# A change to a kernel

A Trainium2 kernel in Tile. Each change is traced through the code before it is run; then its result is given, and at the end why.

## The inputs

From the reference program:

~~~python
D_MODEL = 1024
BATCH = 1
SEQ = 2048
DEPTH = 1
HEAD_DIM = 64
GLA_WIDTH = 3 * D_MODEL // 8
HGRN_WIDTH = 3 * D_MODEL // 8
MLSTM_WIDTH = D_MODEL - GLA_WIDTH - HGRN_WIDTH
GLA_HEADS = GLA_WIDTH // HEAD_DIM
GLA_DK = HEAD_DIM // 2
GLA_GATE_RANK = 16
GLA_GATE_TAU = 16.0
HGRN_HEADS = HGRN_WIDTH // HEAD_DIM
HGRN_DK = HEAD_DIM
MLSTM_HEADS = MLSTM_WIDTH // HEAD_DIM
MLSTM_CONV = 4
D_FF = 4 * D_MODEL
CHUNK = 64
EPS = 1e-6
IN_SPLITS = (GLA_HEADS * GLA_DK, GLA_HEADS * GLA_DK, GLA_WIDTH, GLA_GATE_RANK, GLA_WIDTH,
             HGRN_HEADS * HGRN_DK, HGRN_HEADS * HGRN_DK, HGRN_WIDTH, HGRN_WIDTH,
             2 * MLSTM_WIDTH, MLSTM_WIDTH, MLSTM_HEADS, MLSTM_HEADS, MLSTM_WIDTH)
D_IN = sum(IN_SPLITS)
IN_OFFSETS = tuple(int(o) for o in np.cumsum(IN_SPLITS)[:-1])
kernel_name = 'hybrid_gla_hgrn2_mlstm_adaln_trunk'
_first_inputs = setup_inputs
_narrow_inputs = setup_inputs
~~~

The reference program's inputs, by name, type and shape:

~~~text
x: float32 [1, 2048, 1024]
c: float32 [1, 1024]
w_ada: float32 [1, 1024, 6144]
b_ada: float32 [1, 6144]
norm_mix: float32 [1, 1024]
norm_mlp: float32 [1, 1024]
w_in: float32 [1, 1024, 3736]
gla_w_gate: float32 [1, 16, 192]
gla_b_gate: float32 [1, 192]
gla_norm: float32 [1, 64]
hgrn_lb_logits: float32 [1, 384]
hgrn_norm: float32 [1, 64]
mlstm_conv: float32 [1, 4, 512]
mlstm_gate_b: float32 [1, 8]
mlstm_norm: float32 [1, 256]
w_out: float32 [1, 1024, 1024]
w_ff1: float32 [1, 1024, 4096]
w_ff2: float32 [1, 4096, 1024]
final_norm: float32 [1024]
~~~

## The kernel

This version passes the check below. Parts that the changes do not touch are left out, as marked.

~~~python
import numpy as np
from contextlib import ExitStack
import concourse.bass as bass
from concourse import mybir
F32 = mybir.dt.float32
F32R = mybir.dt.float32r
AF = mybir.ActivationFunctionType
ALU = mybir.AluOpType
AX = mybir.AxisListType
PSUM = bass.MemoryType.PSUM
DRAM = bass.MemoryType.DRAM
P = 128
S = 2048
D = 1024
KT = D // P
TQ = 512
NQ = S // TQ
EPS = 1e-6
NEG = -1e30
GW, HW_, MW = 384, 384, 256
OFF = {}
_o = 0
for _n, _w in (("gq", 192), ("gk", 192), ("gv", 384), ("glow", 16), ("gout", 384),
               ("hq", 384), ("hf", 384), ("hi", 384), ("hout", 384),
               ("mqk", 512), ("mv", 256), ("mi", 4), ("mf", 4), ("mout", 256)):
    OFF[_n] = (_o, _w)
    _o += _w
D_IN = _o
GROUPS = [("f", (("hf", 0, 384),)),
          ("q", (("glow", 0, 16), ("mi", 0, 4), ("mf", 0, 4), ("hq", 0, 384))),
          ("conv", (("mqk", 0, 512),)),
          ("hout", (("hout", 0, 384),)),
          ("gout", (("gout", 0, 384),)),
          ("m", (("mout", 0, 256), ("mv", 0, 256))),
          ("gqk", (("gq", 0, 192), ("gk", 0, 192))),
          ("hi", (("hi", 0, 384),)),
          ("gv", (("gv", 0, 384),))]
GN = [sum(e - b for _, b, e in g) for _, g in GROUPS]
class _K:
    pass
def _chain(gens):
    for g in gens:
        yield from g
def _layout(inp):
    f = lambda n: np.asarray(inp[n])
    a = {}
    x = f("x")[0]
    xt = x.T
    a["xq"] = xt.reshape(KT, P, NQ, TQ).transpose(2, 0, 1, 3)
    a["wada"] = f("w_ada")[0].reshape(KT, P, 6, 4, 256).transpose(2, 3, 1, 0, 4)
    w_in = f("w_in")[0]
    for g, (_, names) in enumerate(GROUPS):
        cols = np.concatenate([w_in[:, OFF[n][0] + b:OFF[n][0] + e] for n, b, e in names], axis=1)
        a[f"wg{g}"] = cols.reshape(KT, P, GN[g]).transpose(1, 0, 2)
    a["wo"] = f("w_out")[0].reshape(KT, P, KT, P).transpose(2, 1, 0, 3)
    a["w1"] = f("w_ff1")[0].reshape(KT, P, 32, P).transpose(2, 1, 0, 3)
    a["w2"] = f("w_ff2")[0].reshape(8, 4, P, 4, 2, P).transpose(0, 3, 2, 4, 1, 5)
    col = lambda v: np.asarray(v).reshape(-1, P).T
    gains = np.concatenate([np.tile(f("gla_norm")[0], 6), np.tile(f("hgrn_norm")[0], 6),
                            f("mlstm_norm")[0]])
    conv = f("mlstm_conv")[0].reshape(4, 4, P).transpose(2, 1, 0).reshape(P, 16)
    a["pc"] = np.concatenate([col(f("c")[0]), col(f("b_ada")[0]), col(f("norm_mix")[0]),
                              col(f("norm_mlp")[0]), col(f("final_norm")), col(gains), conv], axis=1)
    a["lbr"] = f("hgrn_lb_logits")
    a["gateb"] = f("mlstm_gate_b")[0].reshape(2, 4).T
    a["wgate"] = np.concatenate([f("gla_w_gate")[0], f("gla_b_gate")], axis=0)
    a = {k: np.ascontiguousarray(v) for k, v in a.items()}
    j = np.arange(P)
    cst = np.zeros((P, 652), np.float32)
    cst[:, 0:128] = np.eye(P)
    cst[:, 128:256] = 1.0
    cst[:, 256:264] = (j[:, None] // 16 == np.arange(8)[None, :])
    cst[:, 264:392] = np.where(j[:, None] <= j[None, :], 0.0, NEG)
    for pr in range(2):
        cst[:, 392 + pr * 128:520 + pr * 128] = (j[:, None] % 32 == 2 * pr + j[None, :] // 64)
    cst[:, 648:652] = (j[:, None] // 32 == np.arange(4)[None, :])
    a["cst"] = cst
    return a
PC_C, PC_B, PC_NM, PC_NF, PC_FN, PC_G, PC_CV = 0, 8, 56, 64, 72, 80, 88
def trunk(ctx, tc, I, out, stage=9):
    nc = tc.nc
    V, A, G, T = nc.vector, nc.scalar, nc.gpsimd, nc.tensor
    dma = nc.sync.dma_start
    dma_m = G.dma_start
    dma_s = G.dma_start
    pool = lambda name, bufs=1, **k: ctx.enter_context(tc.tile_pool(name=name, bufs=bufs, **k))
    cp = pool("cp")
    dp = pool("dp", space=DRAM)
    psd = pool("psd", 4, space=PSUM)
    psm = pool("psm", 4, space=PSUM)
    mpx, ipx = ExitStack(), ExitStack()
    mpool = lambda name, bufs: mpx.enter_context(tc.tile_pool(name=name, bufs=bufs, side="right"))
    m1 = mpool("m1", 1)
    wp = pool("wp")
    ipool = ipx.enter_context(tc.tile_pool(name="ip", bufs=1))
    cst = cp.tile([P, 652], F32, name="cst")
    dma(out=cst, in_=I["cst"])
    ident = cst[:, 0:128]
    ones = cst[:, 128:256]
    bmask = cst[:, 256:264]
    cmask = cst[:, 264:392]
    pc = cp.tile([P, 104], F32, name="pc")
    dma(out=pc, in_=I["pc"])
    gateb = cp.tile([4, 2], F32, name="gateb")
    dma(out=gateb, in_=I["gateb"])
    wgate = cp.tile([17, 192], F32, name="wgate")
    dma(out=wgate, in_=I["wgate"])
    mod = cp.tile([P, 48], F32, name="mod")
    A1 = cp.tile([P, 16], F32, name="A1")
    cond = cp.tile([P, 8], F32, name="cond")
    epsb = cp.tile([P, 1], F32, name="epsb")
    V.memset(epsb, EPS)
    R = _K()
    R.zq = [dp.tile([TQ, 3, 576], F32, name=f"zq{q}") for q in range(NQ)]
    R.zv = [dp.tile([TQ, 1024], F32, name=f"zv{q}") for q in range(NQ)]
    R.zg = [dp.tile([TQ, 1024], F32, name=f"zg{q}") for q in range(NQ)]
    R.zm = [dp.tile([4, P, TQ], F32, name=f"zm{q}") for q in range(NQ)]
    gm = [cp.tile([P, 2, 128], F32, name=f"gm{i}") for i in range(NQ)]
    for t_ in gm:
        V.memset(t_, 0.0)
    def ahead():
        return tc.high_priority(offset=AHEAD)
    def mm(ps, l, r, start, stop):
        T.matmul(out=ps, lhsT=l, rhs=r, start=start, stop=stop)
    def ln_exp(after):
        with tc.issue_after(after.ins):
            p_ = A.preload_act_table_set("natural_log_exp_and_others")
        return tc.issue_after(p_.ins)
    def split(hi, lo, src):
        A.copy(out=hi, in_=src)
        V.tensor_tensor(out=lo, in0=src, in1=hi.bitcast(F32), op=ALU.subtract)
    def weights(src, n):
        with ahead():
            raw = wp.tile([P, 1024], F32, tag="raw", name="raw", bufs=2)
            r = raw[:, 0:n]
            dma(out=r, in_=src)
            wt = wp.tile([P, 2, 1024], F32R, tag="wt", name="wt", bufs=3)
            split(wt[:, 0, 0:n], wt[:, 1, 0:n], r)
        return wt[:, :, 0:n]
    def ring():
        return wp.tile([P, 2, TQ], F32R, tag="ht", name="ht", bufs=10)
    def m5(shape=(P, TQ)):
        return wp.tile(list(shape), F32, tag="m5", name="m5", bufs=4)
    def stat(tag, bufs):
        return wp.tile([P, TQ], F32, tag=tag, name=tag, bufs=bufs)
    def modulate(hi, lo, src, rs, a_, b_):
        V.scalar_tensor_tensor(out=src, in0=src, scalar=a_, in1=rs, op0=ALU.mult, op1=ALU.mult)
        A.activation(out=hi, in_=src, func=AF.Identity, bias=b_)
        V.scalar_tensor_tensor(out=lo, in0=src, scalar=b_, in1=hi.bitcast(F32), op0=ALU.add, op1=ALU.subtract)
    def sq_acc(sm, src, first):
        if first:
            return A.activation(out=sm, in_=src, func=AF.Square)
        sq = m5()
        last = A.activation(out=sq, in_=src, func=AF.Square)
        V.scalar_tensor_tensor(out=sm, in0=sm, scalar=EPS / 7 * KT, in1=sq, op0=ALU.add, op1=ALU.add)
        return last
    def newton(x, y, t, scale):
        V.tensor_scalar(out=x, in0=x, scalar1=scale, scalar2=EPS, op0=ALU.mult, op1=ALU.add)
        V.tensor_tensor(out=t, in0=y, in1=y, op=ALU.mult)
        V.scalar_tensor_tensor(out=t, in0=t, scalar=-0.5, in1=x, op0=ALU.mult, op1=ALU.mult)
        V.scalar_tensor_tensor(out=y, in0=t, scalar=1.5, in1=y, op0=ALU.add, op1=ALU.mult)
    def rstd(dst, sm, last):
        ps = psd.tile([P, 512], F32, tag="psd", name="ps_ms")
        mm(ps, ones, sm, True, True)
        with ln_exp(last):
            A.activation(out=dst, in_=ps, func=AF.Ln, scale=1.0 / D)
            A.activation(out=dst, in_=dst, func=AF.Exp, scale=-0.5)
        V.tensor_tensor(out=sm, in0=dst, in1=dst, op=ALU.mult)
        V.scalar_tensor_tensor(out=sm, in0=ps, scalar=-0.5 / D, in1=sm, op0=ALU.mult, op1=ALU.mult)
        V.scalar_tensor_tensor(out=dst, in0=sm, scalar=1.5, in1=dst, op0=ALU.add, op1=ALU.mult)
    ada_tags = ["blk", "zt"]
    def ada(m, c, on_pe=False):
        ws = []
        for k in range(0, KT, 2):
            ada_tags.append(ada_tags.pop(0))
            t = m1.tile([P, 2, 256], F32, tag=ada_tags[-1], name="ada_w", bufs=3 if ada_tags[-1] in ("blk", "zt") else 1)
            dma(out=t, in_=I["wada"][m, c, :, k:k + 2, :])
            ws.append(t)
        w = lambda k: ws[k // 2][:, k % 2, :]
        psc = psm.tile([P, 512], F32, tag="psm", name="ps_ada")
        if on_pe:
            for j in range(2):
                for k in range(KT):
                    mm(psc[:, j:j + 1], w(k)[:, 128 * j:128 * j + 128], cond[:, k:k + 1], k == 0, k == KT - 1)
        else:
            acc = m1.tile([P, 256], F32, tag="prod", name="ada_acc")
            V.tensor_scalar(out=acc, in0=w(0), scalar1=cond[:, 0:1], scalar2=None, op0=ALU.mult)
            for k in range(1, KT):
                V.scalar_tensor_tensor(out=acc, in0=w(k), scalar=cond[:, k:k + 1], in1=acc,
                                       op0=ALU.mult, op1=ALU.add)
            yield
            for j in range(2):
                mm(psc[:, j:j + 1], acc[:, 128 * j:128 * j + 128], ones[:, 0:1], True, True)
        o = 8 * m + 2 * c
        V.tensor_tensor(out=mod[:, o:o + 2], in0=psc[:, 0:2], in1=pc[:, PC_B + o:PC_B + o + 2], op=ALU.add)
        if m in (1, 4):
            oa, on = (0, PC_NM) if m == 1 else (8, PC_NF)
            V.scalar_tensor_tensor(out=A1[:, oa + 2 * c:oa + 2 * c + 2], in0=mod[:, o:o + 2], scalar=1.0,
                                   in1=pc[:, on + 2 * c:on + 2 * c + 2], op0=ALU.add, op1=ALU.mult)
        yield
    A.activation(out=cond, in_=pc[:, PC_C:PC_C + 8], func=AF.Sigmoid)
    V.tensor_tensor(out=cond, in0=cond, in1=pc[:, PC_C:PC_C + 8], op=ALU.mult)
    R.sd = [dp.tile([TQ, 576], F32, name=f"sd{q}") for q in range(NQ)]
    R.al = [dp.tile([4, 4, 128], F32, name=f"al{q}") for q in range(NQ)]
    R.zx = [dp.tile([P, KT, TQ], F32, name=f"zx{q}") for q in range(NQ)]
    SH = m1.tile([P, 3, 128], F32, name="SH")
    SG3 = m1.tile([P, 256], F32, name="SG3")
    SG4 = m1.tile([P, 128], F32, name="SG4")
    SC = m1.tile([P, 2, 130], F32, name="SC")
    zero = m1.tile([P, 384], F32R, name="zero")
    vaug = m1.tile([P, 4, 65], F32, name="vaug")
    mcar = m1.tile([4, 1], F32, name="mcar")
    Sd = m1.tile([P, 784], F32, name="Sd")
    for t_ in (SH, SG3, SG4, SC, mcar, Sd):
        G.memset(t_, 0.0)
    G.memset(vaug, 1.0)
    A.activation(out=zero, in_=cst[:, 0:384], func=AF.Copy, scale=0.0)
    def block_pass(q, s):
        c0 = (lambda g: 96 * g + 48 * s) if s < 2 else (lambda g: 384 + 48 * g)
        t = []
        for i in range(3):
            t.append(m1.tile([P, 16, 48], F32, tag="blk", name="blk", bufs=3))
            for g in range(4):
                src = R.zq[q][:, i, c0(g):c0(g) + 48].rearrange("(b t) c -> b t c", t=16)
                dma_m(out=t[i][32 * g:32 * g + 32], in_=src)
        prod = m1.tile([P, 16, 48], F32, tag="prod", name="prod")
        sdt = Sd
        s49 = sdt.rearrange("p (j x) -> p j x", x=49)
        yield
        for d in range(16):
            n = 16 - d
            if d:
                V.tensor_tensor(out=t[1][:, 0:n, :], in0=t[1][:, 0:n, :], in1=t[2][:, d:16, :], op=ALU.mult)
            V.tensor_tensor(out=prod[:, 0:n, :], in0=t[1][:, 0:n, :], in1=t[0][:, d:16, :], op=ALU.mult)
            V.tensor_reduce(out=s49[:, 0:n, d:d + 33:16],
                            in_=prod[:, 0:n, :].rearrange("p j (u c) -> p j u c", c=16),
                            op=ALU.add, axis=AX.X)
            yield 0.15 * n + 0.2
        s48 = sdt[:, 0:768].rearrange("p (j x) -> p j x", x=48)
        for g in range(4):
            o = (6 * g + 3 * s) * 16 if s < 2 else 384 + 48 * g
            dma_m(out=R.sd[q][:, o:o + 48].rearrange("(b j) x -> b j x", j=16), in_=s48[32 * g:32 * g + 32])
        yield
    def gates(q):
        g = gm[q]
        li, y = g[:, 0, :], g[:, 1, :]
        w = lambda n, c=128: m1.tile([P, c], F32, tag="g_" + n, name="g_" + n)
        al, mt, b, be, lf, sm = w("al"), w("mt", 129), w("b"), w("be"), w("lf"), w("sm", 6)
        last = A.activation(out=al, in_=y, func=AF.Abs)
        V.tensor_scalar(out=lf, in0=y, scalar1=0.0, scalar2=None, op0=ALU.min)
# ... lines 251 to 253 left out
        V.tensor_tensor(out=lf, in0=lf, in1=al, op=ALU.subtract)
        V.tensor_tensor_scan(out=b, data0=ones, data1=lf, initial=0.0, op0=ALU.mult, op1=ALU.add)
        V.memset(mt, 0.0)
        for n in range(4):
            r = slice(32 * n, 32 * n + 4)
            V.tensor_copy(out=mt[r, 0:1], in_=mcar if n == 0 else mt[32 * n - 32:32 * n - 28, 128:129])
            V.tensor_tensor_scan(out=mt[r, 1:129], data0=lf[r, :], data1=li[r, :], initial=mt[r, 0:1],
                                 op0=ALU.add, op1=ALU.max)
        V.tensor_copy(out=mcar, in_=mt[96:100, 128:129])
        yield
        V.tensor_tensor(out=al, in0=b, in1=mt[:, 1:129], op=ALU.subtract)
        V.tensor_tensor(out=be, in0=li, in1=b, op=ALU.subtract)
        for n in range(4):
            dma_m(out=R.al[q][n], in_=al[32 * n:32 * n + 4, :])
        ps = psm.tile([P, 512], F32, tag="psm", name="ps_g")
        tr = lambda i, t: T.transpose(out=ps[:, 128 * i:128 * i + 128], in_=t, identity=ident)
        tr(0, be)
        V.tensor_tensor(out=sm[:, 0:1], in0=b[:, 127:128], in1=mt[:, 128:129], op=ALU.subtract)
        V.tensor_tensor(out=sm[:, 1:2], in0=sm[:, 0:1], in1=mt[:, 0:1], op=ALU.add)
        with ln_exp(last):
            A.activation(out=al, in_=al, func=AF.Exp, bias=mt[:, 0:1])
# ... lines 275 to 277 left out
        V.tensor_scalar(out=lf, in0=lf, scalar1=0.125, scalar2=None, op0=ALU.mult)
        V.tensor_scalar(out=sm[:, 2:6], in0=cst[:, 648:652], scalar1=sm[:, 1:2], scalar2=None, op0=ALU.mult)
# ... lines 280 to 282 left out
        gT = m1.tile([P, 4, 4, 4], F32, tag="gT", name="gT", bufs=2)
        V.tensor_copy(out=gT, in_=ps.rearrange("p (i n x) -> p i n x", i=4, n=4)[:, :, :, 0:4])
        ps = psm.tile([P, 512], F32, tag="psm", name="ps_sc")
        for pr in range(2):
            mm(ps[:, 4 * pr:4 * pr + 4], cst[:, 392 + 128 * pr:520 + 128 * pr], sm[:, 2:6], True, True)
        sc = m1.tile([P, 2, 4], F32, tag="sc", name="sc", bufs=2)
        V.tensor_copy(out=sc, in_=ps[:, 0:8].rearrange("p (a c) -> p a c", a=2))
        R.gT, R.sc = gT, sc
        yield
    rows = lambda n: slice(128 * n, 128 * n + 128)
    def load_zt(q, n, L):
        L.zt = []
        for i in range(3):
            t = m1.tile([P, 576], F32, tag="zt", name="zt", bufs=3)
            dma_m(out=t, in_=R.zq[q][rows(n), i])
            L.zt.append(t)
    def load_v(q, n, L):
        L.v = m1.tile([P, 1024], F32, tag="v", name="v")
        dma_m(out=L.v, in_=R.zv[q][rows(n)])
    def load_qk(q, n, L):
        L.qk = m1.tile([P, 4, 128], F32, tag="mqk", name="mqk_t")
        dma_m(out=L.qk, in_=R.zm[q].rearrange("c p t -> p c t")[:, :, rows(n)])
    def load_al(q, n, L):
        L.al = m1.tile([P, 4, 128], F32, tag="alb", name="alb")
        dma_m(out=L.al, in_=R.al[q][n][None].to_broadcast([P, 4, 128]))
    def load_sd(q, n, L):
        L.sd = m1.tile([P, 576], F32, tag="sdt", name="sdt")
        dma_m(out=L.sd, in_=R.sd[q][rows(n)])
    def load_g(q, n, L):
        L.g = m1.tile([P, 1024], F32, tag="gate", name="gate")
        dma_m(out=L.g, in_=R.zg[q][rows(n)])
    def chunk(q, n, L, N):
        nxt = (lambda f: f(q, n + 1, N)) if N else (lambda f: None)
        pt = lambda nm: psm.tile([P, 512], F32, tag="psm", name=nm)
        X = m1.tile([P, 15, 128], F32, tag="X", name="X")
        cs = (0, 128, 256, 384, 448)
        for b4 in range(4):
            ps = pt("ps_t")
            ns = min(4, 15 - 4 * b4)
            for j in range(ns):
                i, ct = divmod(4 * b4 + j, 5)
                T.transpose(out=ps[:, 128 * j:128 * j + 128], in_=L.zt[i][:, cs[ct]:cs[ct] + 128], identity=ident)
            A.copy(out=X[:, 4 * b4:4 * b4 + ns, :], in_=ps[:, 0:128 * ns].rearrange("p (a c) -> p a c", c=128))
            yield
        Q, K, F = X[:, 0:5, :], X[:, 5:10, :], X[:, 10:15, :]
        Tt = m1.tile([P, 640], F32, tag="Tt", name="Tt")
        bl = lambda t, L_: t.rearrange("p a (n h l) -> p (a n) h l", h=2, l=L_)
        V.tensor_tensor(out=Q, in0=Q, in1=F, op=ALU.mult)
        Tl = F.rearrange("p a t -> p (a t)")
# ... lines 332 to 348 left out
        Q128 = m1.tile([P, 5, 128], F32, tag="Q128", name="Q128")
        K128 = m1.tile([P, 5, 128], F32, tag="K128", name="K128")
        t16 = Tl.rearrange("p (n h) -> p n h", h=2)
        Qv, Kv, Q32v = bl(Q, 16), bl(K, 16), bl(Q32, 16)
        K16 = m1.tile([P, 20, 16], F32, tag="K16", name="K16")
        K64 = m1.tile([P, 5, 64], F32, tag="K64", name="K64")
        Q64 = m1.tile([P, 5, 64], F32, tag="Q64", name="Q64")
        A.copy(out=K16, in_=Kv[:, :, 0, :])
        A.copy(out=Q32v[:, :, 0, :], in_=Qv[:, :, 0, :])
        V.tensor_tensor(out=Q32v[:, :, 1, :], in0=Qv[:, :, 1, :],
                        in1=t16[:, :, 0:1].to_broadcast([P, 20, 16]), op=ALU.mult)
        V.tensor_tensor(out=Kv[:, :, 0, :], in0=Kv[:, :, 0, :],
                        in1=t16[:, :, 1:2].to_broadcast([P, 20, 16]), op=ALU.mult)
        T32 = Tt[:, off:off + 20].rearrange("p (a c) -> p a c", c=4)
        V.tensor_tensor(out=Tt[:, off:off + 20], in0=t16[:, :, 0], in1=t16[:, :, 1], op=ALU.mult)
# ... lines 364 to 367 left out
        V.tensor_tensor(out=Tt[:, off:off + 10], in0=t32[:, :, 0], in1=t32[:, :, 1], op=ALU.mult)
        V.tensor_tensor(out=T128, in0=T64[:, :, 0], in1=T64[:, :, 1], op=ALU.mult)
        yield
        sc_ = lambda o, i, t, w: V.tensor_tensor(out=o, in0=i, in1=t.to_broadcast([P, 5, w]), op=ALU.mult)
        sc_(K64[:, :, 0:32], K[:, :, 0:32], T32[:, :, 1:2], 32)
        sc_(Q64[:, :, 32:64], Q32[:, :, 96:128], T32[:, :, 2:3], 32)
# ... lines 374 to 385 left out
        for o in range(2):
            r = slice(64 * o, 64 * o + 64)
            for i in range(2):
                mm(pqk[o][:, 128 * i:128 * i + 128], L.qk[r, 2 + i, :], L.qk[r, i, :], True, True)
        pe = L.al
        for h in range(4):
            V.scalar_tensor_tensor(out=pe[:, h, :], in0=L.al[:, h, :], scalar=gT[0][:, h:h + 1], in1=cmask,
                                   op0=ALU.add, op1=ALU.min)
        with ln_exp(last):
            A.activation(out=pe, in_=pe, func=AF.Exp)
# ... lines 396 to 402 left out
        kw = m1.tile([P, 4, 64], F32, tag="sq", name="kw")
        V.tensor_tensor(out=kw, in0=psk[:, 0:256].rearrange("p (h c) -> p h c", c=64),
                        in1=gT[3][:, :, None].to_broadcast([P, 4, 64]), op=ALU.mult)
        yield
        dsum = m1.tile([P, 12, 16], F32, tag="dsum", name="dsum")
        V.tensor_reduce(out=dsum[:, 0:6, :], in_=L.sd[:, 0:384].rearrange("p (h e t) -> p h t e", e=4, t=16),
                        op=ALU.add, axis=AX.X)
        sg = L.sd[:, 384:576].rearrange("p (h e t) -> p h e t", e=2, t=16)
        V.tensor_tensor(out=dsum[:, 6:12, :], in0=sg[:, :, 0, :], in1=sg[:, :, 1, :], op=ALU.add)
        td = m1.tile([P, 12, 8, 16], F32, tag="tm", name="td")
        for b_ in range(8):
# ... lines 414 to 416 left out
        for pr in range(2):
            mm(psi[:, 130 * pr:130 * pr + 130], L.qk[:, pr, :], SC[:, pr, :], True, True)
        hi_ = m1.tile([P, 4, 65], F32, tag="hi_", name="hi_")
        V.tensor_tensor(out=hi_, in0=psi[:, 0:260].rearrange("p (h c) -> p h c", c=65),
                        in1=gT[1][:, :, None].to_broadcast([P, 4, 65]), op=ALU.mult)
        psv = pt("ps_mv")
        for h in range(4):
            mm(psv[:, 65 * h:65 * h + 65], pe[:, h, :], vaug[:, h, :], True, True)
        V.tensor_tensor(out=hi_, in0=hi_, in1=psv[:, 0:260].rearrange("p (h c) -> p h c", c=65), op=ALU.add)
        psu = pt("ps_mu")
        for pr in range(2):
            mm(psu[:, 130 * pr:130 * pr + 130], kw[:, 2 * pr:2 * pr + 2, :].rearrange("p h c -> p (h c)"),
               vaug[:, 2 * pr:2 * pr + 2, :].rearrange("p h c -> p (h c)"), True, True)
        for h in range(4):
            pr, r, c = h // 2, slice(64 * (h % 2), 64 * (h % 2) + 64), 65 * (h % 2)
            V.scalar_tensor_tensor(out=SC[r, pr, c:c + 65], in0=SC[r, pr, c:c + 65],
                                   scalar=sc[r, pr, n:n + 1], in1=psu[r, 130 * pr + c:130 * pr + c + 65],
                                   op0=ALU.mult, op1=ALU.add)
        yield
        nxt(load_qk)
        nxt(load_al)
        st = m1.tile([P, 56], F32, tag="st40", name="st40")
        den, mu, ss, rs = st[:, 0:4], st[:, 4:8], st[:, 8:24], st[:, 24:40]
        V.scalar_tensor_tensor(out=den, in0=hi_[:, :, 64], scalar=-1.0, in1=hi_[:, :, 64],
                               op0=ALU.mult, op1=ALU.max)
        V.tensor_tensor(out=den, in0=den, in1=gT[2], op=ALU.max)
        V.reciprocal(out=den, in_=den)
        h_ = hi_[:, :, 0:64]
        V.tensor_tensor(out=h_, in0=h_, in1=den[:, :, None].to_broadcast([P, 4, 64]), op=ALU.mult)
        V.tensor_reduce(out=mu, in_=h_, op=ALU.add, axis=AX.X)
        V.tensor_scalar(out=mu, in0=mu, scalar1=1.0 / 64, scalar2=None, op0=ALU.mult)
        V.tensor_tensor(out=h_, in0=h_, in1=mu[:, :, None].to_broadcast([P, 4, 64]), op=ALU.subtract)
        sq = m1.tile([P, 6, 64], F32, tag="sq", name="sq")
        A.activation(out=sq[:, 0:4, :], in_=h_, func=AF.Square)
        V.tensor_reduce(out=ss[:, 12:16], in_=sq[:, 0:4, :], op=ALU.add, axis=AX.X)
        yield
        heads = [(h // 2, 64 * (h % 2), 64) for h in range(6)] + \
                [(3, 32 * h, 32) for h in range(4)] + [(4, 64 + 32 * h, 32) for h in range(2)]
        at_of = {}
        for hs in ((0, 2, 4), (1, 3, 5), (6,), (7,), (8, 10), (9, 11)):
# ... lines 457 to 459 left out
            r = slice(r0, r0 + kk)
            mm(ps[:, 0:128 * nh], zero[r, 0:128], zero[r, 0:128 * nh], True, False)
            for j, hd in enumerate(hs):
                ct = heads[hd][0]
                o = 128 * j
                mm(ps[0:64, o + 64:o + 128], K64[r, ct, :], Q64[r, ct, :], False, False)
                for a in (0, 64):
                    mm(ps[a:a + 32, o + a + 32:o + a + 64], K[r, ct, a:a + 32], Q32[r, ct, a + 32:a + 64],
                       False, False)
                for b_ in range(4):
                    a = 32 * b_
                    mm(ps[a:a + 16, o + a + 16:o + a + 32], K16[r, 4 * ct + b_],
                       Q[r, ct, a + 16:a + 32], False, j == nh - 1)
            at = td[:, hs[0]:hs[-1] + 1:2].rearrange("p a b c -> p a (b c)")
            V.tensor_tensor(out=at, in0=ps[:, 0:128 * nh].rearrange("p (a c) -> p a c", a=nh), in1=at, op=ALU.add)
            for hd in hs:
                at_of[hd] = td[:, hd].rearrange("p b c -> p (b c)")
            yield
        ps1, ps2 = pt("ps_k1"), pt("ps_k2")
        ku = m1.tile([P, 640], F32, tag="ku", name="ku")
        for ct in range(5):
            T.transpose(out=(ps1[:, 128 * ct:128 * ct + 128] if ct < 4 else ps2[:, 0:128]), in_=K128[:, ct, :],
                        identity=ident)
        A.copy(out=ku[:, 0:512], in_=ps1)
# ... lines 484 to 486 left out
        for pr in range(3):
            mm(poh[:, 128 * pr:128 * pr + 128], Q128[:, pr, :], SH[:, pr, :], True, False)
            for h in (2 * pr, 2 * pr + 1):
                mm(poh[:, 64 * h:64 * h + 64], at_of[h], L.v[:, 384 + 64 * h:448 + 64 * h], False, h == 2 * pr + 1)
        psu = pt("ps_uh")
        for pr in range(3):
            mm(psu[:, 128 * pr:128 * pr + 128], ku[:, 128 * pr:128 * pr + 128],
               L.v[:, 384 + 128 * pr:512 + 128 * pr], True, True)
        for h in range(6):
            pr, r, c = h // 2, slice(64 * (h % 2), 64 * (h % 2) + 64), 64 * (h % 2)
            V.scalar_tensor_tensor(out=SH[r, pr, c:c + 64], in0=SH[r, pr, c:c + 64], scalar=T128[r, pr:pr + 1],
                                   in1=psu[r, 128 * pr + c:128 * pr + c + 64], op0=ALU.mult, op1=ALU.add)
        sq = m1.tile([P, 6, 64], F32, tag="sq", name="sq")
        A.activation(out=sq, in_=poh[:, 0:384].rearrange("p (h c) -> p h c", c=64), func=AF.Square)
        V.tensor_reduce(out=ss[:, 6:12], in_=sq, op=ALU.add, axis=AX.X)
# ... lines 502 to 520 left out
        sq = m1.tile([P, 6, 64], F32, tag="sq", name="sq")
        last = A.activation(out=sq, in_=pog[:, 0:384].rearrange("p (h c) -> p h c", c=64), func=AF.Square)
        V.tensor_reduce(out=ss[:, 0:6], in_=sq, op=ALU.add, axis=AX.X)
# ... lines 524 to 530 left out
    def chunk_out(q, n, L):
        pt = lambda nm: psm.tile([P, 512], F32, tag="psm", name=nm)
        poh, pog, h_, rs = L.parts
        hv = lambda t, o, k: t[:, o:o + 64 * k].rearrange("p (h c) -> p h c", c=64)
        mx = m1.tile([P, 1024], F32, tag="tm", name="mx")
# ... lines 536 to 541 left out
        V.tensor_tensor(out=hv(mx, 768, 4), in0=h_, in1=rs[:, 12:16, None].to_broadcast([P, 4, 64]), op=ALU.mult)
        V.tensor_tensor(out=mx, in0=mx, in1=L.g, op=ALU.mult)
# ... lines 544 to 557 left out
    def both(a, b):
        its = [a, b]
        while its:
            for g in list(its):
                try:
                    yield next(g)
                except StopIteration:
                    its.remove(g)
    def mix(q):
        Ls = [_K() for _ in range(4)]
        for f in (load_zt, load_qk, load_v):
            f(q, 0, Ls[0])
        yield from gates(q)
        load_al(q, 0, Ls[0])
        load_sd(q, 0, Ls[0])
        tail = iter(())
        for n in range(4):
            yield from both(chunk(q, n, Ls[n], Ls[n + 1] if n < 3 else None), tail)
            tail = chunk_out(q, n, Ls[n])
        yield from tail
    PASSES = ((0, 0), (0, 1), (1, 0))
    hist = cp.tile([P, 4, 3], F32, name="hist")
    V.memset(hist, 0.0)
    lb = ipool.tile([P, 2, 384], F32, name="lb")
    glT = ipool.tile([17, TQ], F32, name="glT")
    V.memset(glT, 1.0)
    def lower_bound():
        lbw = m1.tile([P, 384], F32, tag="prod", name="lbw")
        dma(out=lbw, in_=I["lbr"].to_broadcast([P, 384]))
        V.tensor_tensor(out=lbw, in0=lbw, in1=lbw, op=ALU.subtract)
        A.activation(out=lbw, in_=lbw, func=AF.Exp)
        V.reciprocal(out=lb[:, 1, :], in_=lbw)
        V.tensor_tensor(out=lbw, in0=lbw, in1=lb[:, 1, :], op=ALU.mult)
        V.tensor_tensor(out=lb[:, 0, :], in0=lbw, in1=lbw, op=ALU.subtract)
        V.tensor_scalar(out=lb[:, 1, :], in0=lb[:, 0, :], scalar1=-1.0, scalar2=1.0, op0=ALU.mult, op1=ALU.add)
    def load_x(q, k):
        xk = m5()
        dma(out=xk, in_=I["xq"][q, k])
        return xk
    def h_stats(xs):
        sm = stat("sm", 2)
        for k in range(KT):
            last = sq_acc(sm, xs(k), k == 0)
        rs = stat("rs", 1)
        rstd(rs, sm, last)
        return rs
    def h_k(k, xk, rs):
        ht = ring()
        modulate(ht[:, 0], ht[:, 1], xk, rs, A1[:, k:k + 1], mod[:, k:k + 1])
        return ht
    def inproj(q, hts, nxt):
        zq, zv, zg = R.zq[q], R.zv[q], R.zg[q]
        st_ = lambda n, tag="st", bufs=3: ipool.tile([P, n], F32, tag=tag, name=tag, bufs=bufs)
        def silu(out, src):
            A.activation(out=out, in_=src, func=AF.Sigmoid)
            V.tensor_tensor(out=out, in0=src, in1=out, op=ALU.mult)
        def conv(ct, src):
# ... lines 615 to 618 left out
            y = st_(512)
            cw = lambda t: pc[:, PC_CV + 4 * ct + t:PC_CV + 4 * ct + t + 1]
            A.activation(out=y, in_=raw[:, 0:512], func=AF.Copy, scale=cw(0))
            for t in range(1, 4):
                V.scalar_tensor_tensor(out=y, in0=raw[:, t:t + 512], scalar=cw(t), in1=y,
                                       op0=ALU.mult, op1=ALU.add)
            A.activation(out=raw[:, 0:512], in_=y, func=AF.Sigmoid)
            V.tensor_tensor(out=y, in0=y, in1=raw[:, 0:512], op=ALU.mult)
            dma_s(out=R.zm[q][ct], in_=y)
        def evac(kind, ti, ps, n):
# ... lines 629 to 632 left out
            if kind == "f":
# ... lines 634 to 636 left out
                V.tensor_tensor(out=s_, in0=s_, in1=lb[:, 1, :], op=ALU.mult)
                V.tensor_tensor(out=s_, in0=s_, in1=lb[:, 0, :], op=ALU.add)
                V.tensor_tensor(out=k_, in0=k_, in1=lb[:, 1, :], op=ALU.mult)
                dma_s(out=zq[r, 2, 0:384], in_=s_)
                dma_s(out=zq[r, 1, 0:384], in_=k_)
            elif kind == "q":
                silu(s_[:, 0:384], ps[:, 24:408])
                V.tensor_copy(out=s_[:, 384:408], in_=ps[:, 0:24])
                gate_in(q, ti, s_[:, 384:408])
                dma_s(out=zq[r, 0, 0:384], in_=s_[:, 0:384])
            elif kind == "gqk":
                A.activation(out=s_[:, 0:192], in_=ps[:, 0:192], func=AF.Copy, scale=float(32 ** -0.5))
                A.copy(out=s_[:, 192:384], in_=ps[:, 192:384])
                dma_s(out=zq[r, 0:2, 384:576], in_=s_.rearrange("p (a c) -> p a c", a=2))
            elif kind == "m":
                A.activation(out=s_[:, 0:256], in_=ps[:, 0:256], func=AF.Sigmoid)
                A.copy(out=s_[:, 256:512], in_=ps[:, 256:512])
                dma_s(out=zg[r, 768:1024], in_=s_[:, 0:256])
                dma_s(out=zv[r, 768:1024], in_=s_[:, 256:512])
            elif kind in ("hi", "gv"):
                A.copy(out=s_, in_=ps[:, 0:n])
                o = 384 if kind == "hi" else 0
                dma_s(out=zv[r, o:o + n], in_=s_)
            else:
                if kind == "hout":
                    A.activation(out=s_, in_=ps[:, 0:n], func=AF.Sigmoid)
                else:
                    silu(s_, ps[:, 0:n])
                o = 384 if kind == "hout" else 0
                dma_s(out=zg[r, o:o + n], in_=s_)
        def part(g, c0, n, ps, kk):
            kind = GROUPS[g][0]
            w = weights(I[f"wg{g}"][:, 2 * kk:2 * kk + 2, c0:c0 + n], 2 * n).rearrange("p a (k n) -> p a k n", k=2)
            for ti in range(len(ps)):
                for k2 in range(2):
                    k = 2 * kk + k2
                    t = slice(128 * ti, 128 * ti + 128)
                    for i, (a, b) in enumerate(PASSES):
                        first, fin = k == 0 and i == 0, k == KT - 1 and i == 2
                        if kind == "conv":
                            mm(ps[ti], w[:, b, k2, t], hts[k][:, a, :], first, fin)
                        else:
                            mm(ps[ti][:, :n], hts[k][:, a, t], w[:, b, k2, :], first, fin)
                if kk == 3:
# ... lines 681 to 684 left out
        banks = lambda n, pl=psd, tag="psd": [pl.tile([P, 512], F32, tag=tag, name="ps_ip") for _ in range(n)]
# ... lines 686 to 689 left out
        for g, items in enumerate(work):
            last = g == len(GROUPS) - 1 and q < NQ - 1
            if last:
                rs = nxt.pop()
            pss = [banks(nb, pl, tag) for _, _, _, nb, pl, tag in items]
            for kk in range(4):
                if last and kk == 1:
                    nxt.extend([h_k(k, load_x(q + 1, k), rs) for k in range(2)])
                for it, ps in zip(items, pss):
                    part(it[0], it[1], it[2], ps, kk)
                if g == 3 and kk == 0 and q < NQ - 1:
                    nxt.append(h_stats(lambda k: load_x(q + 1, k)))
                yield
            if GROUPS[g][0] == "q":
                gla_gate(q)
        if last:
            nxt.extend([h_k(k, load_x(q + 1, k), rs) for k in range(2, KT)])
    def gate_in(q, ti, sm):
        r = slice(32 * ti, 32 * ti + 4)
        ps = psm.tile([P, 512], F32, tag="psm", name="ps_gt")
        T.transpose(out=ps[0:16, 0:128], in_=sm[:, 0:16], identity=ident)
        T.transpose(out=ps[0:4, 128:256], in_=sm[:, 16:20], identity=ident)
        T.transpose(out=ps[0:4, 256:384], in_=sm[:, 20:24], identity=ident)
        A.copy(out=glT[0:16, 128 * ti:128 * ti + 128], in_=ps[0:16, 0:128])
        for i in range(2):
            V.tensor_scalar(out=gm[q][r, i, :], in0=ps[0:4, 128 + 128 * i:256 + 128 * i],
                            scalar1=gateb[:, i:i + 1], scalar2=None, op0=ALU.add)
    def gla_gate(q):
        ga = [ipool.tile([P, 2, 192], F32, tag="st", name="ga", bufs=3) for _ in range(2)]
        gn = [ipool.tile([P, 2, 192], F32, tag="cvr", name="gn", bufs=2) for _ in range(2)]
        for tp in range(2):
            ps = psm.tile([P, 512], F32, tag="psm", name="ps_gl")
            for ti in range(2):
                t = 2 * tp + ti
                mm(ps[:, 192 * ti:192 * ti + 192], glT[:, 128 * t:128 * t + 128], wgate, True, True)
            pv = ps[:, 0:384].rearrange("p (a c) -> p a c", a=2)
            last = A.activation(out=ga[tp], in_=pv, func=AF.Abs)
# ... lines 727 to 736 left out
    R.x1 = [dp.tile([P, KT, TQ], F32, name=f"x1{q}") for q in range(NQ)]
    def outproj_in(q):
        mt = []
        for c in range(KT):
            raw = m5()
            dma(out=raw, in_=R.zx[q][:, c, :])
            mt.append(ring())
            split(mt[c][:, 0], mt[c][:, 1], raw)
        return mt
    def outproj(q, mt, rate):
        sm = stat("sm", 2)
        for dt in range(KT):
            xr = load_x(q, dt)
            w = weights(I["wo"][dt].rearrange("p c n -> p (c n)"), 1024)
            ps = psd.tile([P, 512], F32, tag="psd", name="ps_op")
            for c in range(KT):
                for i, (a, b) in enumerate(PASSES):
                    mm(ps, w[:, b, 128 * c:128 * c + 128], mt[c][:, a], c == 0 and i == 0, c == KT - 1 and i == 2)
                if c % 2:
                    pump(1.3, rate)
            with ahead():
                V.scalar_tensor_tensor(out=xr, in0=ps, scalar=mod[:, 16 + dt:17 + dt], in1=xr,
                                       op0=ALU.mult, op1=ALU.add)
                last = sq_acc(sm, xr, dt == 0)
                dma(out=R.x1[q][:, dt, :], in_=xr)
        return sm, last
    def ffn_in(q, sm, last):
        rs = stat("rs", 1)
        rstd(rs, sm, last)
        h2 = []
        for k in range(KT):
            t = m5()
            dma(out=t, in_=R.x1[q][:, k, :])
            h2.append(ring())
            modulate(h2[k][:, 0], h2[k][:, 1], t, rs, A1[:, 8 + k:9 + k], mod[:, 24 + k:25 + k])
        return h2
    def f1(fp, h2, ft):
        w = weights(I["w1"][ft].rearrange("p c n -> p (c n)"), 1024)
        hd = fp.tile([P, 2, TQ], F32R, tag="hd", name="hd", bufs=5)
        ps = psd.tile([P, 512], F32, tag="psd", name="ps_f1")
        for k in range(KT):
            for i, (a, b) in enumerate(PASSES):
                mm(ps, w[:, b, 128 * k:128 * k + 128], h2[k][:, a], k == 0 and i == 0, k == KT - 1 and i == 2)
            if k % 2:
                pump(1.3, RATE[1])
# ... lines 782 to 788 left out
    def f2(fp, hds, b, acc, sm, hook=None):
        rate = RATE[1] if hook is None else 0.0
        for dp_ in range(4):
            w = weights(I["w2"][b, dp_].rearrange("p d f n -> p (d f n)"), 1024)
            for d in range(2):
                dt = 2 * dp_ + d
                ps = psd.tile([P, 512], F32, tag="psd", name="ps_f2")
                for f in range(4):
                    for i, (a, c) in enumerate(PASSES):
                        o = 512 * d + 128 * f
                        mm(ps, w[:, c, o:o + 128], hds[f][:, a, :], f == 0 and i == 0, f == 3 and i == 2)
                    if f % 2:
                        pump(1.3, rate)
                with ahead():
                    V.scalar_tensor_tensor(out=acc[:, dt, :], in0=ps, scalar=mod[:, 40 + dt:41 + dt],
                                           in1=acc[:, dt, :], op0=ALU.mult, op1=ALU.add)
                    if b == 7:
                        last = sq_acc(sm, acc[:, dt, :], dt == 0)
                if hook and dt == 0:
                    hook()
        return last if b == 7 else None
    def final(q, acc, sm, last):
        rs = stat("rs", 1)
        rstd(rs, sm, last)
        for dt in range(KT):
            V.scalar_tensor_tensor(out=acc[:, dt, :], in0=acc[:, dt, :],
                                   scalar=pc[:, PC_FN + dt:PC_FN + dt + 1], in1=rs,
                                   op0=ALU.mult, op1=ALU.mult)
            if dt % 4 == 3:
                dma(out=out[q, :, dt - 3:dt + 1, :], in_=acc[:, dt - 3:dt + 1, :])
    prog = _K()
    prog.ready, prog.blocks, prog.mixed, prog.nb, prog.nm = 0, 0, 0, 0, 0
    def all_blocks():
        for q in range(NQ):
            for s_ in range(3):
                for c in block_pass(q, s_):
                    prog.nb += 1
                    yield c
            prog.blocks = q + 1
    def all_mixes():
        for q in range(NQ):
            for c in mix(q):
                prog.nm += 1
                yield c
            prog.mixed = q + 1
    bg_, mg = all_blocks(), all_mixes()
    credit = [0.0]
    NB, NM = 54, 110
    def step():
        can_b = prog.blocks < prog.ready
        can_m = prog.mixed < prog.blocks
        if can_b and can_m:
            can_m = (prog.nb - NB) / NB >= prog.nm / NM
        g = mg if can_m else bg_ if can_b else None
        if g is None:
            return 1e9
        c = next(g, None)
        return 0.8 if c is None else c
    def pump(us, rate):
        credit[0] = min(credit[0] + us * rate, 8.0)
        while credit[0] > 0:
            credit[0] -= step()
            if credit[0] < -1e6:
                credit[0] = 0.0
    def finish(q):
        while prog.mixed <= q:
            step()
    xs = []
    for tag, n in (("X", 3), ("tm", 3), ("v", 2)):
        t = m1.tile([P, n, TQ], F32, tag=tag, name="x0")
        for i in range(n):
            dma(out=t[:, i, :], in_=I["xq"][0, len(xs)])
            xs.append(t[:, i, :])
    rs = h_stats(lambda k: xs[k])
    hts = []
    ada_tags[:] = ["blk", "zt", "mqk", "alb", "sdt", "Q128", "K128", "ku", "Tt"] + ["blk", "zt"] * 2
    def start(c):
        g1 = ada(1, c)
        next(g1)
        for _ in _chain((ada(0, c, True), g1)):
            pass
    start(0)
    bg = [ada(m, c) for m in (2, 4, 3, 5) for c in range(4)]
    bg = _chain(bg)
    for q in range(NQ):
        nxt = []
        it = inproj(q, hts, nxt)
        n = 0
        while True:
            if q == 0 and n < 4:
                hts += [h_k(k, xs[k], rs) for k in (2 * n, 2 * n + 1)]
                if n == 2:
                    lower_bound()
            elif q == 0:
                next(bg, None)
            if next(it, it) is it:
                break
            if q == 0 and n < 3:
                start(n + 1)
            elif n == 3:
                ada_tags[:] = ["blk", "zt"]
            n += 1
        if q == 0:
            for _ in bg:
                pass
        hts = nxt
        prog.ready = q + 1
        if stage == 1:
            return R
    ipx.close()
    fp = ctx.enter_context(tc.tile_pool(name="fp", bufs=1))
    finish(0)
    sm = outproj(0, outproj_in(0), RATE[1])
    h2 = ffn_in(0, *sm)
    for q in range(NQ):
        acc = fp.tile([P, KT, TQ], F32, tag="acc", name="acc")
        for k in range(0, KT, 4):
            dma(out=acc[:, k:k + 4, :], in_=R.x1[q][:, k:k + 4, :])
        hds = [f1(fp, h2, ft) for ft in range(4)]
        for b in range(7):
            nh = [f1(fp, h2, 4 * b + 4)]
            f2(fp, hds, b, acc, None)
            nh += [f1(fp, h2, 4 * b + 4 + i) for i in range(1, 4)]
            hds = nh
        nx = []
        hook = None
        if q < NQ - 1:
            finish(q + 1)
            sm1 = outproj(q + 1, outproj_in(q + 1), RATE[2])
            hook = lambda: nx.append(ffn_in(q + 1, *sm1))
        sm = stat("sm", 2)
        last = f2(fp, hds, 7, acc, sm, hook)
        final(q, acc, sm, last)
        if nx:
            h2 = nx[0]
    mpx.close()
    return R
RATE = (0.6, 0.42, 0.2)
AHEAD = 60
_OUT_SHAPE = (4, P, KT, TQ)
def kernel(**inputs):
    import concourse.bacc as _bacc
    import concourse.tile as _tile
    from concourse.bass_utils import run_bass_kernel_spmd as _run
    nc = _bacc.Bacc("TRN2", target_bir_lowering=False, num_devices=1)
    arrays = _layout(inputs)
    I = {n: nc.dram_tensor(n, a.shape, mybir.dt.from_np(a.dtype), kind="ExternalInput").ap()
         for n, a in arrays.items()}
    out = nc.dram_tensor("out", _OUT_SHAPE, F32, kind="ExternalOutput").ap()
# ... lines 938 to 941 left out
    o = r.results[0]["out"]
    return np.ascontiguousarray(o.transpose(0, 3, 2, 1).reshape(1, S, D))
~~~

## The check

Each version is built for the chip and then run in the instruction-level simulator with its race detector on. The run must end, and the outputs must be finite and agree with the reference within bounds. A version can fail by a data race, a semaphore race, a deadlock, NaN or inf, wrong values, a read of memory that it has not written, or a refusal by the build. The simulator fills memory that was never written with NaN and refuses most reads of bytes that still belong to an earlier tile. Tile gives a tile its slot at its first write; tiles of one tag take their slots in the order in which the code first writes them, while other ready work may be reordered; a deadlock over slots is found when the kernel is built.

## Change 1, to the kernel above

~~~diff
--- before.py
+++ after.py
@@ -47,7 +47,7 @@
     x = f("x")[0]
     xt = x.T
     a["xq"] = xt.reshape(KT, P, NQ, TQ).transpose(2, 0, 1, 3)
-    a["wada"] = f("w_ada")[0].reshape(KT, P, 6, 4, 256).transpose(2, 3, 1, 0, 4)
+    a["wada"] = f("w_ada")[0].reshape(KT, P, 6, 2, 512).transpose(2, 3, 1, 0, 4)
     w_in = f("w_in")[0]
     for g, (_, names) in enumerate(GROUPS):
         cols = np.concatenate([w_in[:, OFF[n][0] + b:OFF[n][0] + e] for n, b, e in names], axis=1)
@@ -168,35 +168,38 @@
         V.tensor_tensor(out=sm, in0=dst, in1=dst, op=ALU.mult)
         V.scalar_tensor_tensor(out=sm, in0=ps, scalar=-0.5 / D, in1=sm, op0=ALU.mult, op1=ALU.mult)
         V.scalar_tensor_tensor(out=dst, in0=sm, scalar=1.5, in1=dst, op0=ALU.add, op1=ALU.mult)
-    ada_tags = ["blk", "zt"]
-    def ada(m, c, on_pe=False):
+    ada_tags = []
+    def ada(m, o, n, on_pe=False):
+        h, o_ = divmod(o, 512)
+        kn = 512 // n
         ws = []
-        for k in range(0, KT, 2):
+        for k in range(0, KT, kn):
             ada_tags.append(ada_tags.pop(0))
-            t = m1.tile([P, 2, 256], F32, tag=ada_tags[-1], name="ada_w", bufs=3 if ada_tags[-1] in ("blk", "zt") else 1)
-            dma(out=t, in_=I["wada"][m, c, :, k:k + 2, :])
+            t = m1.tile([P, kn, n], F32, tag=ada_tags[-1], name="ada_w", bufs=3 if ada_tags[-1] in ("blk", "zt") else 1)
+            dma(out=t, in_=I["wada"][m, h, :, k:k + kn, o_:o_ + n])
             ws.append(t)
-        w = lambda k: ws[k // 2][:, k % 2, :]
+        w = lambda k: ws[k // kn][:, k % kn, :]
         psc = psm.tile([P, 512], F32, tag="psm", name="ps_ada")
+        nt = n // P
         if on_pe:
-            for j in range(2):
+            for j in range(nt):
                 for k in range(KT):
                     mm(psc[:, j:j + 1], w(k)[:, 128 * j:128 * j + 128], cond[:, k:k + 1], k == 0, k == KT - 1)
         else:
-            acc = m1.tile([P, 256], F32, tag="prod", name="ada_acc")
+            acc = m1.tile([P, 512], F32, tag="prod", name="ada_acc")[:, 0:n]
             V.tensor_scalar(out=acc, in0=w(0), scalar1=cond[:, 0:1], scalar2=None, op0=ALU.mult)
             for k in range(1, KT):
                 V.scalar_tensor_tensor(out=acc, in0=w(k), scalar=cond[:, k:k + 1], in1=acc,
                                        op0=ALU.mult, op1=ALU.add)
             yield
-            for j in range(2):
+            for j in range(nt):
                 mm(psc[:, j:j + 1], acc[:, 128 * j:128 * j + 128], ones[:, 0:1], True, True)
-        o = 8 * m + 2 * c
-        V.tensor_tensor(out=mod[:, o:o + 2], in0=psc[:, 0:2], in1=pc[:, PC_B + o:PC_B + o + 2], op=ALU.add)
+        d = 8 * m + o // P
+        V.tensor_tensor(out=mod[:, d:d + nt], in0=psc[:, 0:nt], in1=pc[:, PC_B + d:PC_B + d + nt], op=ALU.add)
         if m in (1, 4):
-            oa, on = (0, PC_NM) if m == 1 else (8, PC_NF)
-            V.scalar_tensor_tensor(out=A1[:, oa + 2 * c:oa + 2 * c + 2], in0=mod[:, o:o + 2], scalar=1.0,
-                                   in1=pc[:, on + 2 * c:on + 2 * c + 2], op0=ALU.add, op1=ALU.mult)
+            oa, on = (o // P, PC_NM + o // P) if m == 1 else (8 + o // P, PC_NF + o // P)
+            V.scalar_tensor_tensor(out=A1[:, oa:oa + nt], in0=mod[:, d:d + nt], scalar=1.0,
+                                   in1=pc[:, on:on + nt], op0=ALU.add, op1=ALU.mult)
         yield
     A.activation(out=cond, in_=pc[:, PC_C:PC_C + 8], func=AF.Sigmoid)
     V.tensor_tensor(out=cond, in0=cond, in1=pc[:, PC_C:PC_C + 8], op=ALU.mult)
@@ -862,13 +865,14 @@
     rs = h_stats(lambda k: xs[k])
     hts = []
     ada_tags[:] = ["blk", "zt", "mqk", "alb", "sdt", "Q128", "K128", "ku", "Tt"] + ["blk", "zt"] * 2
-    def start(c):
-        g1 = ada(1, c)
+    def start(o, n, on_pe=True):
+        g1 = ada(1, o, n)
         next(g1)
-        for _ in _chain((ada(0, c, True), g1)):
+        g0 = ada(0, o, n, on_pe)
+        for _ in _chain((g0, g1) if on_pe else (g1, g0)):
             pass
-    start(0)
-    bg = [ada(m, c) for m in (2, 4, 3, 5) for c in range(4)]
+    start(0, 256)
+    bg = [ada(m, o, 512) for m in (2, 4, 3, 5) for o in (0, 512)]
     bg = _chain(bg)
     for q in range(NQ):
         nxt = []
@@ -879,12 +883,13 @@
                 hts += [h_k(k, xs[k], rs) for k in (2 * n, 2 * n + 1)]
                 if n == 2:
                     lower_bound()
-            elif q == 0:
+            elif q == 0 and n % 2 == 0:
                 next(bg, None)
             if next(it, it) is it:
                 break
-            if q == 0 and n < 3:
-                start(n + 1)
+            if q == 0 and n == 0:
+                start(256, 256)
+                start(512, 512, False)
             elif n == 3:
                 ada_tags[:] = ["blk", "zt"]
             n += 1
~~~

### Trace

1. The hunks in order.
 - `_layout`: `wada` goes from `[6,4,P,KT,256]` to `[6,2,P,KT,512]`.
 - `ada(m, o, n, on_pe)`: new argument meaning. It touches the weight tiles (tags from `ada_tags`), the index into `I["wada"]`, tag `prod`, a `psm` bank, and columns of `mod`, `pc`, `A1`.
 - `ada_tags` starts empty.
 - `start(o, n, on_pe)`: order of the two generators depends on `on_pe`.
 - `bg`: 8 generators instead of 16.
 - Loop: `next(bg)` only on even `n`; both remaining starts are at `n == 0`.

2. Layout and index. `reshape(KT, P, 6, 2, 512).transpose(2, 3, 1, 0, 4)` puts model column `512*h + o_` of part m at `[m, h, p, k, o_]`.
 - `start(0,256)`: h=0, o_=0, kn=2, slice `[P,2,256]`.
 - `start(256,256)`: h=0, o_=256, slice 256:512, in bounds.
 - o=512, n=512: h=1, o_=0, kn=1, slice `[P,1,512]`.
 The tile `[P, kn, n]` matches in each case. `ws[k // kn][:, k % kn, :]` for kn=1 gives `ws[k][:, 0, :]`, and 8 tiles were appended. For kn=2 it is the old formula with 4 tiles. Row k of the weights meets `cond[:, k:k+1]` as before.

3. Tile sizes. Both forms hold 512 fp32, 2048 bytes, the same as the old `[P,2,256]`. Tags `mqk` and `alb` hold 512 fp32, `sdt` and `zt` 576, the others 640 or more, so no slot grows. `prod` takes `[P,512]`, 2048 bytes, against the 3072 bytes of `[P,16,48]`. SBUF use does not change.

4. Output columns. `d = 8*m + o//P`, nt = n/128.
 - o=0 and o=256 with nt=2 give columns 0:2 and 2:4; o=512 with nt=4 gives 4:8.
 - In `bg`, o=0 and 512 with nt=4 give 0:4 and 4:8.
 All 8 columns of each m are written once. `A1` for m=1 is at `o//P`, for m=4 at `8 + o//P`, with `PC_NM + o//P` or `PC_NF + o//P`. That equals the old `2*c` form for c = o/256. m=0 and m=1 come from the three starts, and 2,4,3,5 from `bg`.

5. PSUM in `ada`. Four single-column matmuls, each with start and stop, now go into one bank. Does a later start lose an earlier column? The Trainium skill's PSUM page says that the first-matmul flag clears bits over the bank and quadrants, not data. No column is accumulated afterwards on the vector path, so columns 0..3 keep their sums. On the PE path nt is still 2, and group j=0 is finished before j=1 starts. The V read `psc[:, 0:nt]` covers only written columns and takes one PSUM input.

6. The single `prod` slot. In `start(512, 512, False)`, `next(g1)` writes g1's `acc`, which its own matmuls read later. g0 now also writes an `acc`. Does g0's wait for a slot that g1's matmuls release only after g0? The order is `(g1, g0)` when `on_pe` is false, so g1's four matmuls are traced before g0 writes `acc`. No cycle. For the 256 starts g0 is on the PE and takes no `prod`, so `(g0, g1)` is harmless. In `bg`, `_chain` finishes one generator before the next begins, so each `acc` is read before its successor's write. `lbw`, also `prod`, is written at n=2, after both starts of n=0 are traced whole and before `bg` begins at n=4.

7. Weight tags while the list has 13 entries. Indices taken:
 - start 0: 0-3 and 4-7.
 - start 256: g1 takes 8-11 (Tt, blk, zt, blk); g0 takes 12,0,1,2 (zt, blk, zt, mqk).
 - start 512: g1 takes 3-10 (alb, sdt, Q128, K128, ku, Tt, blk, zt); g0 takes 11,12,0,1,2,3,4,5 (blk, zt, blk, zt, mqk, alb, sdt, Q128).
 Within one generator no tag exceeds its bufs. Older holders are read by V chains or PE groups traced earlier and needing nothing newer. For example g0's alb waits for V's k=0 step of g1, which needs only that tile and `acc`.

8. Weight tags after `ada_tags[:] = ["blk", "zt"]` at n=3. A `bg` generator now loads 8 tiles, 4 per tag, with `bufs=3`. All 8 DMAs are traced before any V read. Is this a slot deadlock?
 - Tile 6 (fourth of its tag) needs tile 0 released.
 - Tile 0's only reader is `V.tensor_scalar(out=acc, in0=w(0), ...)`, which needs tile 0's DMA, `cond` and the `prod` slot.
 - `prod` is freed by the previous generator's matmuls, or by `lower_bound`.
 - Tile 7 likewise needs only the k=1 step.
 The V chain reads one tile per step, so tiles 0 and 1 are released before 6 and 7 are wanted by steps k=6 and k=7. The DMA sits on sync and the reader on V, so even strict queue order closes no cycle. A PE form with all 8 tiles live would hold them (j outer, k inner), but no 512-wide call uses `on_pe`.

9. Could the stalled sync DMA hold back weights that V needs first? Any V work traced before the chain depends on loads traced before tile 6. Later `weights` loads are not needed by the k=0 step. No cycle.

10. Time of first reads. `h_k(k)` reads `A1[:, k]` and `mod[:, k]`.
 - n=0 reads 0,1, written by `start(0, 256)`.
 - After `next(it)` at n=0 both other starts run, writing 2..7.
 - n=1, 2, 3 read 2,3 then 4,5 then 6,7.
 `mod[:, 16+dt]`, `24+k`, `40+dt` and `A1[:, 8+k]` are read after the q loop, and `for _ in bg: pass` drains everything at q=0. With one step per two trips more is left for the drain, which is complete.

11. `psm` banks against `inproj`, whose `work` table is left out. Each generator writes its `psc` and V reads it before the next is written, so one bank at a time suffices, as with the old interleaving inside group 0. The n=0 starts are traced after the first `next(it)`, the point where `start(1)` stood, so group 0's banks are first written ahead of them in both versions. `bg` results are not read by `inproj`, so a `psc` that waits for a group's banks does not block that group.

12. Remaining places. The x0 tiles (X, tm, v) are in no ada tag. `prog.ready` is 0 during q=0, so no `block_pass` or `mix` competes for blk or zt. `elif n == 3` still fires. `acc` is now a slice, as `r = raw[:, 0:n]` is elsewhere, and is sliced again. In parts 0 and 1, columns 4..7 of `mod` for m=0 move from PE sums to fp32 V sums, a rounding-level change.

13. Weighing. No fault was found. The riskiest new access is the fourth tile of `blk` or `zt` in a `bg` generator with three slots; it is closed by `V.tensor_scalar(out=acc, in0=w(0), ...)` for `blk` and by the k=1 step for `zt`, which free the first tile of each tag without needing any later one. Next is the second `acc` in `start(512, 512, False)`, closed by `(g1, g0)`. The forecast is a pass, with residual risk in the builder's handling of the slot wait and in the hidden `work` lines.

Verdict before the run: it passes the check (chance of passing: 88 in 100).

### Result

The version passed the check.

## Why change 1 passed

A near version deadlocked:

~~~text
DeadlockException: Deadlock detected!
Tile cvr_668 (needed by I-669, InstTensorCopy from kernel.py::619) is waiting for a slot of tag 'cvr' (without tag= or offset=, a tile's tag is its name) of pool 'ip' (bufs=2); all of that tag's slots are held by cvr_632, cvr_650.
Tile g_mt_7585 (needed by I-7597, InstMemset from kernel.py::259) is waiting for a slot of tag 'g_mt' (without tag= or offset=, a tile's tag is its name) of pool 'm1' (bufs=1); all of that tag's slots are held by g_mt_3494.
Tile ada_acc_400 (needed by I-401, InstTensorScalarPtr from kernel.py::190) is waiting for a slot of tag 'prod' of pool 'm1' (bufs=1); all of that tag's slots are held by ada_acc_374.
[cut]
~~~

From that version to this one:

~~~diff
--- before.py
+++ after.py
@@ -869,5 +869,6 @@
         g1 = ada(1, o, n)
         next(g1)
-        for _ in _chain((ada(0, o, n, on_pe), g1)):
+        g0 = ada(0, o, n, on_pe)
+        for _ in _chain((g0, g1) if on_pe else (g1, g0)):
             pass
     start(0, 256)
~~~

The place most likely to break is the single `prod` slot in `start(512, 512, False)`. `next(g1)` fills g1's `ada_acc` and stops at the `yield` before the matmuls that read it. With `on_pe` false, g0 writes an `ada_acc` too. The passing line `(g0, g1) if on_pe else (g1, g0)` traces g1's four matmuls first, so the slot is free before g0's first write.

The near version always chained g0 first. Its message says so: `ada_acc_400`, needed by I-401 (`InstTensorScalarPtr`, g0's opening product), waits for `prod` (bufs=1), held by `ada_acc_374`. Only g1's matmuls release 374. They come later in the code, and g1's `ps_ada` is first written after g0's, whose matmuls need `ada_acc_400`. That return leg is likely, since the message does not name it. The `cvr_668` and `g_mt_7585` waits are likely knock-on effects.

In the original kernel g0 was always `ada(0, c, True)`, which takes no `prod`. The 256-wide starts keep that form. The deciding rule, that tiles of one tag are first written in code order and need a free slot, comes from the stated check; the message confirms the slot wait. The near version deadlocked while being built, so it gave no program for a chip.

The trace in hindsight. The forecast was right. Step 6 decided it: it asked whether g0 waits for a slot that g1's matmuls release, and closed it with `(g1, g0)`, the very order the near version lacks. One side remark of step 10 is false: it says that more is left for the drain. The 9 groups of `inproj` yield 36 times, so `next(bg, None)` runs at the even n from 4 to 36, 17 times, against 8 generators of two yields each, 16 steps. Nothing is left for `for _ in bg: pass`, and the conclusion that `bg` completes at q=0 stands. The tag indices of step 7 and the four-tiles-in-three-slots count of step 8 recount correctly. Step 13 ranked step 8's slot above this one, though the near run shows step 6's place is the one that broke. Step 9's queue argument and step 11's bank argument rested partly on a guess and on the left-out `work` lines; the pass settles both for the build and the simulator.

To carry over. When a generator that pauses between filling a single-buffered tile and reading it gains a partner using the same tag, check that the paused one's readers are traced before the partner's first write.
